# A change to a kernel

A Trainium2 kernel in raw Bass. Each change is traced through the code before it is run; then its result is given, and at the end why.

## The inputs

From the reference program:

~~~python
D_MODEL = 1024
BATCH = 1
SEQ = 256
DEPTH = 2
N_MIXERS = 4
ALPHA = (2 * DEPTH) ** 0.25
BETA = (8 * DEPTH) ** -0.25
LN_EPS = 1e-5
ML_HEADS = 4
ML_DV = D_MODEL // ML_HEADS
ML_DK = ML_DV // 2
ML_CHUNK = 64
ML_IN = 2 * ML_HEADS * ML_DK + 2 * D_MODEL + 4 * ML_HEADS
GLA_HEADS = 4
GLA_DK = D_MODEL // 2 // GLA_HEADS
GLA_DV = D_MODEL // GLA_HEADS
GLA_RANK = 16
GLA_TAU = 16.0
GLA_CHUNK = 32
GLA_IN = 2 * GLA_HEADS * GLA_DK + 2 * D_MODEL + 2 * GLA_RANK
LRU_WIDTH = D_MODEL
LRU_BLOCKS = 4
LRU_BW = LRU_WIDTH // LRU_BLOCKS
CONV_WIDTH = 4
LRU_C = 8.0
LRU_IN = 2 * LRU_WIDTH
MLA_HEADS = 8
MLA_NOPE = 128
MLA_ROPE = 64
MLA_DV = 128
MLA_Q_RANK = 384
MLA_KV_RANK = 256
MLA_IN = MLA_Q_RANK + MLA_KV_RANK + MLA_ROPE
ROPE_THETA = 10000.0
Q_BLOCK = 128
N_EXPERTS = 16
EXPERT_FF = 1024
CAPACITY_FACTOR = 2
N_MLSTM = (DEPTH - 0 + N_MIXERS - 1) // N_MIXERS
N_GLA = (DEPTH - 1 + N_MIXERS - 1) // N_MIXERS
N_LRU = (DEPTH - 2 + N_MIXERS - 1) // N_MIXERS
DEPTH_2 = 1
def setup_inputs(seed=0):
    out = dict(first_inputs(seed))
    for name, value in second_inputs(seed + 1).items():
        if name != "x":
            out[name + "_2"] = value
    return out
def setup_inputs(seed=0):
    import zlib
    import numpy as np
    out = dict(_drawn_inputs(seed))
    spreads = {}
    factors = {'mlstm_norm_g': 8.0,
     'gla_gate_b': 5.401,
     'gla_norm_g': 8.0,
     'attn_norm_2': 7.44,
     'ffn_norm_2': 3.907,
     'conv_b_2': 3.917,
     'final_norm_2': 2.865}
    for name, (base, spread) in spreads.items():
        noise = np.random.default_rng([zlib.crc32(name.encode()), seed]).standard_normal(out[name].shape)
        drawn = base * np.exp(spread * noise) if base else spread * noise
        out[name] = __import__('jax').numpy.asarray(drawn.astype(out[name].dtype))
    for name, factor in factors.items():
        out[name] = (out[name] * factor).astype(out[name].dtype)
    return out
~~~

## The kernel

This version passes the check below. Parts that the changes do not touch are left out, as marked.

~~~python
import math
from contextlib import ExitStack
import numpy as np
import concourse.bass as bass
from concourse import mybir
ALU = mybir.AluOpType
ACT = mybir.ActivationFunctionType
AX = mybir.AxisListType
F32 = mybir.dt.float32
U8 = mybir.dt.uint8
P = 128
S = 256
TT = S // P
D = 1024
KC = D // P
# ... lines 16 to 20 left out
H = 4
DK = 128
DV = 256
# ... lines 24 to 26 left out
E = 16
# ... lines 28 to 30 left out
AH = 16
# ... lines 32 to 34 left out
FF = 2816
FB = FF // P
UPT = FF // S
# ... lines 38 to 40 left out
T_MLSTM = 0
T_MOE = [8, 112]
T_GLA = 104
T_QKV = 208
T_WO = 214
# ... lines 46 to 49 left out
WROW = 3 * P
# ... lines 51 to 58 left out
    slots, before, held = [], [], []
    last = {s: None for s in range(SLOTS)}
    for n in range(T_DOWN + N_DOWN):
        layer = next((i for i, base in enumerate(T_MOE) if base <= n < base + E * TPE), None)
# ... lines 63 to 80 left out
        last[key] = n
    return slots, before, held
SLOT_OF, TILE_BEFORE, HELD_SLOTS = ring_plan()
def constants():
    i = np.arange(P)
    ident = np.eye(P, dtype=np.float32)
    flip = ident[::-1].copy()
    after = np.where(i[:, None] > i[None, :], BIG, 0).astype(np.float32)
    before = np.where(i[:, None] < i[None, :], BIG, 0).astype(np.float32)
# ... lines 90 to 107 left out
def build_in(nc, t, out, ctx):
    def sem(name):
        return ctx.enter_context(nc.semaphore(name))
    def sbuf(name, cols, dt=F32):
        return ctx.enter_context(nc.sbuf_tensor(name, [P, cols], dt))
    ring = sbuf("weight_ring", SLOTS * TILE)
    consts = sbuf("consts", 4 * P + CAP + DEPTH * E)
    ident = consts[:, 0:P]
# ... lines 116 to 128 left out
    ng_t = sbuf("head_gain", D)
    small = sbuf("small", 256)
    room = sbuf("phase_room", ROOM)
    x_tok = x_tok_t[:, :].rearrange("p (t d) -> p t d", t=TT)
    acc = acc_t[:, :].rearrange("p (t d) -> p t d", t=TT)
# ... lines 134 to 143 left out
    stats = small[:, 0:48].rearrange("p (n s) -> p n s", s=6)
# ... lines 145 to 148 left out
    qT = qkT_t[:, 0:H * S]
    kT = qkT_t[:, H * S:2 * H * S]
    v_aug = v_t.rearrange("p (t h w) -> p t h w", t=TT, w=VW)
    gate = gate_t.rearrange("p (t d) -> p t d", t=TT)
    gates_all = gate_t[:, 0:S]
    row_soft = mix_t[0:H, 40:552]
    row_m = mix_t[0:H, 552:1064]
    row_b = mix_t[0:H, 1064:1576]
    row_a = gb_t[0:H, 0:512]
    row_max = gb_t[0:H, 512:1024]
    wgate_t = mix_t[:, 3240 - 144:3240]
    wgate = wgate_t[:, 0:128].rearrange("p (k n) -> p k n", k=KC)
    decay = mix_t[:, 1704:1704 + 2 * 2 * 384].rearrange("p (b d n) -> p b d n", b=2, d=2)
# ... lines 162 to 167 stand in the diff
    b_cum = b_t.rearrange("p (n s) -> p n s", s=S)
    q_diff_t = mix_t[:, 2048:3072]
    wglr = b_t[:, 0:KC * 2 * RANK].rearrange("p (k n) -> p k n", k=KC)
# ... lines 171 to 182 left out
    ROUNDS, FIRST_ROUND = (4, 6), 8
# ... lines 184 to 209 left out
    bias_flip = acc_t[:, :].rearrange("p (b h n) -> p b h n", b=2, h=4)
# ... lines 211 to 235 left out
    def right_block(i, odd, half):
        rows = min(4, FB - 4 * i)
# ... lines 238 to 253 stand in the diff
    def tokens_sum(u, x):
        if SUMS_OF[u] == 4:
# ... lines 256 to 262 left out
    def product_done(eng, u, x, k=HALF - 1):
        if x == 4 or (x == 5 and u in OUTPUTS):
            eng.wait_ge(tile_used, T_BLOCK[u] + (1 if x == 5 else 2))
# ... lines 266 to 268 left out
    PS = [ctx.enter_context(nc.psum_tensor(f"bank{i}", [P, 512], F32)) for i in range(8)]
    bias_dram = nc.dram_tensor("bias_rows_dram", (AH, WROW), F32, kind="Internal")
# ... lines 271 to 273 left out
    tile_used = sem("tile_used")
# ... lines 275 to 281 left out
    gain_landed = sem("gain_landed")
    router_landed = sem("router_landed")
    ones_ready = sem("ones_ready")
    masks_ready = sem("masks_ready")
    tokens_ready = sem("tokens_ready")
    tr_done = sem("tr_done")
    tr_act, tr_dve = sem("tr_act"), sem("tr_dve")
# ... lines 289 to 295 stand in the diff
    dve_seq, act_seq = sem("dve_seq"), sem("act_seq")
# ... lines 297 to 304 left out
    gate_scalars = sem("gate_scalars")
    mb_done, scores_done = sem("mb_done"), sem("scores_done")
    spread_done = sem("spread_done")
# ... lines 308 to 314 stand in the diff
    z_done, z_ready, z_soft = sem("z_done"), sem("z_ready"), sem("z_soft")
# ... lines 316 to 341 left out
    relb_done, relb_copied, relb_stored = sem("relb_done"), sem("relb_copied"), sem("relb_stored")
    bias_landed = [sem("bias_landed0"), sem("bias_landed1")]
    s_done, max_done, probs_exp = sem("s_done"), sem("max_done"), sem("probs_exp")
# ... lines 345 to 349 left out
    taps_done, conv_done, ff_silu, ff_ready = sem("taps_done"), sem("conv_done"), sem("ff_silu"), sem("ff_ready")
    final_sum, final_square, final_total = sem("final_sum"), sem("final_square"), sem("final_total")
    blocks_summed, out_done, out_taken = sem("blocks_summed"), sem("out_done"), sem("out_taken")
# ... lines 353 to 367 left out
    def landings(n):
        twice = range(T_UP, T_DOWN)
# ... lines 370 to 375 stand in the diff
        def link(self, ins):
# ... lines 377 to 384 left out
    U_X0, U_Y0, U_M0, U_X1, U_Y1, U_M1, U_ATT, U_FFN, U_OUT = range(9)
    def tokens_count(use, tt):
# ... lines 387 to 394 stand in the diff
            return TT * LAYER_NORMS[3] + 2 * tt + (1 if n == LAYER_NORMS[3] else 2)
# ... lines 396 to 398 left out
    block = ctx.enter_context(nc.Block())
    @block.sync
    def _(sp):
        def free(n):
            if TILE_BEFORE[n] == HELD:
                sp.wait_ge(o_copied, AH // 2)
            elif TILE_BEFORE[n] is not None:
                sp.wait_ge(tile_used, TILE_BEFORE[n] + 1)
                if TILE_BEFORE[n] in [T_BLOCK[u] for u in OUTPUTS]:
                    sp.wait_ge(weights_summed[4], HALF * (T_BLOCK.index(TILE_BEFORE[n]) + 1))
            elif SLOT_OF[n] >= SLOTS:
                sp.wait_ge(tokens_ready, tokens_count(U_Y0 if n < T_GLA else U_Y1, TT - 1))
        def load(n, src, dst=None):
            free(n)
            sp.dma_start(slot(n) if dst is None else dst, src).then_inc(landed[SLOT_OF[n]], 16)
# ... lines 414 to 422 left out
        def experts(layer):
            ws = [t[w][layer].rearrange("e (p r k) n -> e r p (k n)", p=P, k=4)
                  for w in ("moe_w_gate", "moe_w_up", "moe_w_down")]
            for i in range(E * TPE):
                e, c = divmod(i, TPE)
                n, src = T_MOE[layer] + i, ws[c // 2][e, c % 2]
# ... lines 429 to 435 left out
                else:
                    dst, src = (x.rearrange("p (k n) -> p k n", k=4) for x in (slot(n), src))
# ... lines 438 to 440 left out
        for tt in range(TT):
# ... lines 442 to 460 left out
        for layer in range(DEPTH):
# ... lines 462 to 487 left out
        for i in range(2 * TT):
            tt, c = i // 2, slice(512 * (i % 2), 512 * (i % 2 + 1))
            sp.wait_ge(final_rows, i + 1)
            sp.dma_start(out[0, tt * P:(tt + 1) * P, c], acc[:, tt, c]).then_inc(out_landed, 16)
        sp.wait_ge(out_landed, 16 * 2 * TT)
    @block.gpsimd
    def _(pool):
        def row(dst, src, s):
            pool.dma_start(dst, src.partition_broadcast(P)).then_inc(s, 16)
# ... lines 497 to 503 left out
        nc.gpsimd.memset(rms_eps, RMS_EPS).then_inc(ones_ready, 1)
        nc.gpsimd.memset(v_aug[:, :, :, DV:VW], 1.0).then_inc(ones_ready, 1)
        nc.gpsimd.memset(bias_rows[:, S:WROW], BIG).then_inc(ones_ready, 1)
# ... lines 507 to 509 left out
        row(ng_t[:, :], t["mlstm_norm_g"][0], gain_landed)
        pool.wait_ge(small_landed[2], 16)
        nc.gpsimd.tensor_copy(level_masks[:, :], masks_f32).then_inc(masks_ready, 1)
# ... lines 513 to 520 stand in the diff
                last = nc.gpsimd.tensor_tensor(gate[:, i, c], gate[:, i, c], ng_t[:, c], ALU.mult)
            last.then_inc(gate_ready, 1)
        def first_weight_sums(u):
            for j in range(2):
                arrived(pool, T_BLOCK[u] + j)
            for k in range(HALF):
                a, b = weight_block(u, 0, 1)[:, k], weight_block(u, 0, 0)[:, k]
                nc.gpsimd.tensor_tensor(a, a, b, ALU.subtract).then_inc(weights_summed[1], 1)
        def last_weight_sums(u):
            for x, second in ((3, 0), (4, 1)):
                for k in range(HALF):
                    product_done(pool, u, x - 2)
                    pool.wait_ge(weights_summed[2], HALF * u + k + 1)
                    a, b = weight_block(u, 1, 1)[:, k], weight_block(u, second, 0)[:, k]
                    nc.gpsimd.tensor_tensor(b, a, b, ALU.subtract).then_inc(weights_summed[x], 1)
        def moe_small(layer, u_moe):
# ... lines 537 to 540 left out
            rows = [t["ln_g"][layer, 1], t["ln_b"][layer, 1], t["attn_norm_2"][0]]
            for i in range(ROUNDS[layer] // 2):
                pool.dma_start(norm_blocks[8 * i:8 * i + 8], rows[i].rearrange("(n p) -> n p", p=P)
# ... lines 544 to 552 stand in the diff
        moe_small(0, U_M0)
        pool.wait_ge(tile_used, T_GLA)
# ... lines 555 to 571 left out
        for i in range(4 * N_LEVELS):
# ... lines 573 to 575 left out
            to = diffs[key][x]
# ... lines 577 to 587 left out
        for part in (1, 2):
            output_gate(1, part)
        first_weight_sums(O_GLA)
        pool.wait_ge(gla_out, 2 * TT)
        norm_rows(t["ln_g"][1, 0], t["ln_b"][1, 0])
# ... lines 593 to 607 stand in the diff
        for j in range(3):
            pool.dma_start(conv_rows[:, j], t["conv_w_2"][0, j].rearrange("(n p) -> n p", p=P)
                           ).then_inc(small_landed[4], 16)
        pool.dma_start(conv_rows[:, 3], t["conv_b_2"][0].rearrange("(n p) -> n p", p=P)
# ... lines 612 to 617 stand in the diff
        bias_of(3)
        last_weight_sums(V_ATT)
        for u in (O_ATT, *UPS):
            first_weight_sums(u)
            last_weight_sums(u)
    @block.tensor
    def _(pe):
        mm = nc.tensor.matmul
        turn = nc.tensor.transpose
        def keep_busy(n, bank, left=consts[:, 0:P], right=consts[:, 0:S]):
            for _ in range(n):
                mm(bank[:, 0:right.shape[-1]], left, right, start=True, stop=True, skip_group_check=True)
        def turn_only(src, use, i):
# ... lines 631 to 635 left out
            for k in range(KC):
# ... lines 637 to 639 left out
                if k % 4 == 3:
                    last.then_inc(tr_done, 1)
# ... lines 642 to 650 left out
        def transposes(src, use, between=0):
            for i in range(TT):
                turn_only(src, use, i)
                if i == 0:
                    keep_busy(between, PS[3])
# ... lines 656 to 662 stand in the diff
            tt = p % 2
            for k in chunks:
                last = mm(bank[:, :], xT[:, k, tt * P:(tt + 1) * P], w[:, k, :],
                          start=(k == 0), stop=(k == KC - 1), skip_group_check=True)
            if chunks[-1] < KC - 1:
# ... lines 668 to 676 stand in the diff
                4: (tokens_block(1, 1), 1, 0)}[x]
            made = {4: 4, 5: 1, 6: 2, 7: 3}
# ... lines 679 to 692 stand in the diff
                if u in TURNED:
                    for c in range(4):
                        last = mm(bank[:, c * P:(c + 1) * P], w[:, k, c * P:(c + 1) * P], left[:, k],
                                  start=(first and c == 0), stop=(k == HALF - 1), skip_group_check=True)
                else:
                    last = mm(bank[:, :], left[:, k], w[:, k], start=first, stop=(k == HALF - 1),
                              skip_group_check=True)
                if x == 3 or k == HALF - 1:
                    if x == 4:
                        last.then_inc(tile_used, 1 if u in OUTPUTS else 2)
                    else:
                        last.then_inc(tile_used if x == 5 and u in OUTPUTS else out_done, 1)
        def block_project(u, use=None, src=acc):
# ... lines 706 to 718 left out
        def mlstm():
# ... lines 720 to 734 left out
            mm(PS[7][0:AH, 0:S], rel_T, dist_hot, start=True, stop=True).then_inc(relb_done, 1)
# ... lines 736 to 753 left out
            for c in range(4):
                for k in range(KC):
                    last = mm(PS[2 + c // 2][:, (c % 2) * S:(c % 2 + 1) * S], w[:, k, c * P:(c + 1) * P], xT[:, k, :],
                              start=(k == 0), stop=(k == KC - 1))
# ... lines 758 to 783 stand in the diff
                for s in range(TT):
# ... lines 785 to 796 stand in the diff
                        srcs = range(tt + 1) if d == 0 else range(tt, TT)
                        for s in srcs:
                            c = ((0, 2)[s] + tt - s if d == 0 else (0, 1)[s] + tt) * P
# ... lines 800 to 823 stand in the diff
            turn_only(x_tok, U_X1, 0)
            turned_bank(U_X1, 0)
            block_product(V_GLA, 1)
# ... lines 827 to 839 left out
            turn(PS[5][:, 0:8], gate_b_rows, ident[0:8, 0:8]).then_inc(glr_done, 1)
# ... lines 841 to 847 left out
            pe.wait_ge(out_taken, 9 * V_GLA + 6)
            for x in (1, 2):
                block_product(QK_GLA, x)
            pe.wait_ge(out_taken, 9 * V_GLA + 9)
            for x in (3, 6, 5, 7, 4):
                block_product(QK_GLA, x)
            def fill(first, last):
                while first < last:
# ... lines 856 to 863 stand in the diff
            pe.wait_ge(out_taken, 9 * QK_GLA + 9)
# ... lines 865 to 897 left out
        def moe(layer, use):
# ... lines 899 to 935 left out
            for e in range(E):
# ... lines 937 to 980 left out
                if 0 <= e - FIRST_ROUND < ROUNDS[layer]:
                    blocks = 4 * ROUNDS[layer]
                    pe.wait_ge(blocks_landed, 8 * sum(ROUNDS[:layer + 1]))
                    for i in range(4):
                        pick = 4 * (e - FIRST_ROUND) + i
# ... lines 986 to 1090 left out
        def ffn():
# ... lines 1092 to 1134 left out
            pe.wait_ge(out_taken, 9 * UPS[-1] + 6)
# ... lines 1136 to 1138 left out
            pe.wait_ge(out_taken, 9 * (UPS[-1] + 1))
# ... lines 1140 to 1156 left out
    def _(act):
# ... lines 1158 to 1160 left out
        def copy_turned(use, tt):
            for b in ((0, 1), (2,))[tt]:
                act.wait_ge(tr_done, 4 * use + b + 1)
                half = 4 * (b % 2)
                f(xT[:, half:half + 4, tt * P:(tt + 1) * P], PS[b][:, :].rearrange("p (k n) -> p k n", k=4), ACT.Copy
                  ).then_inc(tr_act, 1)
# ... lines 1167 to 1181 stand in the diff
            c = slice(tt * heads, (tt + 1) * heads)
            act.wait_ge(var_ready, var_count(norm, tt))
            f(deviation[:, c], meanvar[:, c, 1], ACT.Sqrt, bias=ln_eps).then_inc(root_done, 1)
        def scale_heads(layer, tt):
            m = TT * layer + tt
# ... lines 1187 to 1193 stand in the diff
            f(small[:, 250:251], ones[:, 0:1], ACT.Exp)
# ... lines 1195 to 1197 left out
        def mlstm():
            copy_transposes(U_X0)
            act.wait_ge(tile_used, T_MLSTM + 1)
# ... lines 1201 to 1204 left out
            f(bias_rows[:, 0:S], PS[7][0:AH, 0:S], ACT.Copy, scale=-1.0).then_inc(relb_copied, 1)
            act.wait_ge(gates_done, 1)
            f(gates_all, PS[4][:, 0:S], ACT.Identity, bias=gate_bias).then_inc(gates_biased, 1)
            act.wait_ge(gates_split, 1)
            link(f(row_soft, PS[6][0:H, :], ACT.Abs))
            link(f(row_soft, row_soft, ACT.Exp, scale=-1.0))
            f(row_soft, row_soft, ACT.Ln, bias=1.0).then_inc(gate_soft, 1)
            act.wait_ge(tile_used, T_MLSTM + 2)
# ... lines 1213 to 1218 stand in the diff
            for h in range(H):
# ... lines 1220 to 1224 left out
                own = w.rearrange("p d (c n) -> p d c n", c=3)[:, :, 0:3:2, :]
# ... lines 1226 to 1241 stand in the diff
            copy_turned(U_M0, 0)
            root(LAYER_NORMS[0], 1)
            exp_ahead()
        def gla():
            copy_turned(U_X1, 1)
            act.wait_ge(glr_done, 1)
            f(glrT, PS[4][:, 0:S], ACT.Copy).then_inc(glr_copied, 1)
            act.wait_ge(glr_done, 2)
            f(gate_b_cols, PS[5][:, 0:8], ACT.Copy).then_inc(glr_copied, 1)
# ... lines 1251 to 1254 left out
            for i in range(4 * N_LEVELS):
# ... lines 1256 to 1258 left out
                    act.wait_ge(scaled_done, i - 3)
# ... lines 1260 to 1269 stand in the diff
                copy_turned(U_Y1, tt)
# ... lines 1271 to 1274 left out
        def moe(layer, use):
            copy_turned(use, 1)
            act.wait_ge(logits_part, layer + 1)
            f(part_t, PS[0][:, 0:S], ACT.Copy).then_inc(logits_copied, 1)
# ... lines 1279 to 1289 left out
            for e in range(E):
# ... lines 1291 to 1299 left out
                f(silu_g, PS[2][:, 0:S], ACT.Silu).then_inc(silu_done, 1)
                act.wait_ge(turned, n + 2)
                act.wait_ge(comb_done, 2 * n + 1)
                f(selT, PS[2][:, S:2 * S], ACT.Copy).then_inc(turned_copied, 1)
# ... lines 1304 to 1321 left out
        def attention():
# ... lines 1323 to 1331 left out
            def weigh(pair):
                for h in (2 * pair, 2 * pair + 1):
                    exps(h)
# ... lines 1335 to 1363 left out
        def ffn():
# ... lines 1365 to 1370 left out
            for s, i in enumerate(CONV_ORDER):
# ... lines 1372 to 1377 left out
                for c in range(4):
                    n = 2 * i + c % 2 + FB * (c // 2)
                    src = PS[c // 2][:, (c % 2) * S:(c % 2 + 1) * S] if s == 0 else pre[s % 2][:, c]
                    f(conv[:, s % 2, c], src, ACT.Identity, scale=conv_cols[:, 2, n:n + 1],
                      bias=conv_cols[:, 3, n:n + 1]).then_inc(taps_done, 1)
                if s % 2 == 0:
                    for done in range(max(s - 1, 0), s + 1):
                        act.wait_ge(conv_done, done + 1)
                        f(conv[:, done % 2, 0:2], conv[:, done % 2, 0:2], ACT.Silu).then_inc(ff_silu, 1)
# ... lines 1387 to 1407 left out
    def _(dve):
# ... lines 1409 to 1411 left out
        def copy_transposes(use):
            dve.wait_ge(tr_done, 4 * use + 4)
# ... lines 1414 to 1422 stand in the diff
            dve.wait_ge(root_done, root_count(HEAD_NORMS[layer], tt))
            v.reciprocal(inv_spread[:, n0:n0 + H], deviation[:, n0:n0 + H]).then_inc(heads_inv, 1)
# ... lines 1425 to 1431 stand in the diff
            for j in rest:
                last = v.bn_stats(stats[:, 2 * tt + j], halves[j])
# ... lines 1434 to 1456 left out
        def left_and_right_sums(u):
            v.tensor_tensor(tokens_sum(u, 1), tokens_block(1, 0), tokens_block(1, 1), ALU.add).then_inc(blocks_summed, 1)
            dve.wait_ge(blocks_summed, 4 * SUMS_OF[u] + 1)
            v.tensor_tensor(tokens_sum(u, 2), tokens_sum(u, 1), tokens_block(0, 0), ALU.subtract).then_inc(blocks_summed, 1)
            dve.wait_ge(blocks_summed, 4 * SUMS_OF[u] + 2)
# ... lines 1462 to 1464 left out
        def second_weight_sums(u):
            for k in range(HALF):
                dve.wait_ge(weights_summed[1], HALF * u + k + 1)
                product_done(dve, u, 3, k)
                a, b = weight_block(u, 1, 1)[:, k], weight_block(u, 0, 1)[:, k]
                v.tensor_tensor(a, a, b, ALU.subtract).then_inc(weights_summed[2], 1)
        def stream(tt, j):
            return x_tok[:, tt, j * 512:(j + 1) * 512]
        def add_product(u, number, x, tt, j, scale=None, op=ALU.add):
            product_done(dve, u, x)
            if number > 1:
                dve.wait_ge(out_taken, 9 * u + number - 1)
            bank = PS[BLOCK_BANKS[u][x]]
# ... lines 1478 to 1481 left out
            last.then_inc(out_taken, 1)
        def take_value(u, number, x, tt, j, op=ALU.add):
            product_done(dve, u, x)
            if number > 1:
                dve.wait_ge(out_taken, 9 * u + number - 1)
            bank, tokens, scale = PS[BLOCK_BANKS[u][x]][:, :], slice(tt * P, (tt + 1) * P), None
            if u == V_ATT:
                to = av[:, tt, 512 * j:512 * (j + 1)]
            elif u in TURNED:
                bank = bank.rearrange("p (c n) -> p c n", n=P)
                if u == QK_GLA:
                    to = (kT if j else qT).rearrange("p (c n) -> p c n", n=S)[:, :, tokens]
                    scale = None if j else DK ** -0.5
                elif u in (QK_LOW, QK_HIGH):
                    at = 8 * j + 4 * (u - QK_LOW)
                    to = aqk[:, at:at + 4, tokens]
                    if j == 0:
# ... lines 1499 to 1504 stand in the diff
                last = v.tensor_copy(to, bank) if scale is None else v.tensor_scalar(to, bank, scale, None, ALU.mult)
            elif scale is None:
                last = v.tensor_tensor(to, to, bank, op)
            else:
                last = v.scalar_tensor_tensor(to, bank, scale if op == ALU.add else -scale, to, ALU.mult, ALU.add)
            last.then_inc(out_taken, 1)
# ... lines 1511 to 1515 left out
        def middle_values(u):
            take_value(u, 4, 6, 0, 1)
            take_value(u, 5, 5, 0, 1)
            take_value(u, 6, 5, 1, 1, None)
            take_value(u, 7, 7, 1, 1)
            take_value(u, 8, 7, 1, 0, None)
        def last_values(u):
            take_value(u, 9, 4, 1, 0, ALU.subtract)
        def residual_norm(use, u):
# ... lines 1525 to 1530 left out
            dve.wait_ge(out_taken, 9 * u + 2)
# ... lines 1532 to 1542 left out
            dve.wait_ge(out_taken, 9 * u + 9)
            layer_norm(use, 1, [stream(1, 0), stream(1, 1)], (0,))
        def mlstm():
            v.memset(xT_t[:, 0:S], 0.0).then_inc(zeros_ready, 1)
            copy_transposes(U_X0)
            dve.wait_ge(tile_used, T_MLSTM + 1)
# ... lines 1549 to 1555 left out
            dve.wait_ge(ones_ready, 1)
# ... lines 1557 to 1567 left out
            v.tensor_tensor(row_m, row_b, row_max, ALU.add).then_inc(gate_rows, 1)
# ... lines 1569 to 1571 left out
            left_and_right_sums(V_MLSTM)
# ... lines 1573 to 1580 stand in the diff
                    dve.wait_ge(num_done, h - 1)
                w = decay[:, h % 2]
                for d in range(2):
# ... lines 1584 to 1590 stand in the diff
            def weigh(h):
                dve.wait_ge(decay_done, h + 1)
                dve.wait_ge(scores_done, h + 1)
                w, sc = decay[:, h % 2], PS[6]
                for d, c, n, q in ((0, 0, 256, 0), (0, 256, 128, 384), (1, 0, 128, 0), (1, 128, 256, 256)):
                    last = v.tensor_tensor(w[:, d, c:c + n], w[:, d, c:c + n], sc[:, q:q + n], ALU.mult)
                last.then_inc(weights_done, 1)
            def take_head(h):
                dve.wait_ge(num_done, h + 1)
                for o in range(4):
                    last = v.tensor_reduce(den[:, o:o + 1], PS[o][:, DV:VW], AX.X, ALU.max,
                                           apply_absolute_value=True)
                link(last)
                floor = floor_cols.rearrange("p (d t h) -> p t d h", d=2, t=TT)[:, :, :, h]
                dens = den.rearrange("p (t d) -> p t d", t=TT)
# ... lines 1606 to 1640 stand in the diff
            copy_transposes(U_X1)
# ... lines 1642 to 1665 left out
            dve.wait_ge(out_taken, 9 * (QK_GLA + 1))
            def scale(m):
# ... lines 1668 to 1670 left out
                for w in range(2):
                    dve.wait_ge(decays_exp, 2 * m + w + 1)
                    c = w * H * S + 512 * x
                    v.tensor_tensor(qk_dec[:, w, 512 * x:512 * (x + 1)], qkT_t[:, c:c + 512],
                                    PS[4 + 2 * x + w][:, :], ALU.mult).then_inc(scaled_done, 1)
            def place(m):
# ... lines 1677 to 1680 left out
                src = PS[2 + x][:, :].rearrange("p (c h n) -> p c h n", c=TT, h=2)
# ... lines 1682 to 1724 left out
        def moe(layer, use):
# ... lines 1726 to 1735 left out
            work, pick, count = affT_t[0:E, :], picked_t[0:E, :], work_t[0:E, :]
# ... lines 1737 to 1930 left out
        def final_norm():
# ... lines 1932 to 1934 left out
            def add(tt, j, bank, op=ALU.add):
# ... lines 1936 to 2019 left out
~~~

## The check

Each version is built for the chip and then run in the instruction-level simulator with its race detector on. The run must end, and the outputs must be finite and agree with the reference within bounds. A version can fail by a data race, a semaphore race, a deadlock, NaN or inf, wrong values, a read of memory that it has not written, or a refusal by the build. The simulator fills memory that was never written with NaN and refuses most reads of bytes that still belong to an earlier tile.

## Change 1, to the kernel above

~~~diff
--- before.py
+++ after.py
@@ -162,6 +162,7 @@
     gate_bias = small[:, 80:81]
     a_cols = small[:, 96:112]
     floor_cols = small[:, 112:128]
+    max_cols = small[:, 160:176]
     den = small[:, 128:132]
     inv_den = small[:, 132:136]
     b_t = mix_t[:, 0:2 * H * S]
@@ -238,16 +239,17 @@
         w = ring[:, SLOT_OF[T_DOWN + i] * TILE:SLOT_OF[T_DOWN + i] * TILE + rows * D]
         return w.rearrange("p (k n) -> p k n", k=rows)[:, odd::2, 512 * half:512 * (half + 1)]
     STEPS = (1, 2, 3, 6, 5, 7, 4)
-    V_MLSTM, O_MLSTM, V_GLA, QK_GLA, O_GLA, QK_LOW, QK_HIGH, V_ATT, O_ATT = range(9)
-    UPS = range(9, 9 + UPT // 2)
-    T_BLOCK = (T_MLSTM + 2, T_MLSTM + 6, T_GLA, T_GLA + 2, T_GLA + 6, T_QKV, T_QKV + 2, T_QKV + 4, T_WO,
+    V_MLSTM, G_MLSTM, O_MLSTM, V_GLA, QK_GLA, O_GLA, QK_LOW, QK_HIGH, V_ATT, O_ATT = range(10)
+    UPS = range(10, 10 + UPT // 2)
+    T_BLOCK = (T_MLSTM + 2, T_MLSTM + 4, T_MLSTM + 6, T_GLA, T_GLA + 2, T_GLA + 6, T_QKV, T_QKV + 2, T_QKV + 4, T_WO,
                *range(T_UP + 1, T_DOWN, 2))
     OUTPUTS, TURNED = (O_MLSTM, O_GLA, O_ATT), (QK_GLA, QK_LOW, QK_HIGH, *UPS)
     HALF = KC // 2
     BLOCK_BANKS = [{1: a, 2: b, 3: c, 6: a, 5: d, 7: a, 4: b} for a, b, c, d in (
         (0, 1, 2, 3), (4, 5, 6, 7), (0, 1, 2, 3), (2, 3, 0, 1), (4, 5, 6, 7), (4, 5, 6, 7), (0, 1, 2, 3), (0, 1, 2, 3),
         (4, 5, 6, 7), *(((0, 1, 2, 3) if u % 2 == 0 else (4, 5, 6, 7)) for u in UPS))]
-    SUMS_OF = (0, 1, 2, 2, 3, 4, 4, 4, 5, *(6 for _ in UPS))
+    BLOCK_BANKS.insert(G_MLSTM, {1: 5, 2: 7, 3: 4, 6: 5, 5: 7, 7: 5, 4: 6})
+    SUMS_OF = (0, 0, 1, 2, 2, 3, 4, 4, 4, 5, *(6 for _ in UPS))
     sums_room = {2: gb_t[:, :]}
     def tokens_block(tt, second):
         return xT[:, HALF * second:HALF * (second + 1), tt * P:(tt + 1) * P]
@@ -289,7 +291,7 @@
     proj_act, proj_dve = sem("proj_act"), sem("proj_dve")
     piece_done = sem("piece_done")
     piece_out = sem("piece_out")
-    gate_ready = sem("gate_ready")
+    gate_act, gate_ready = sem("gate_act"), sem("gate_ready")
     var_ready = sem("var_ready")
     root_done = sem("root_done")
     x_sum = sem("x_sum")
@@ -308,7 +310,7 @@
     decay_done = sem("decay_done")
     weights_done = sem("weights_done")
     num_done = sem("num_done")
-    head_out = sem("head_out")
+    head_read = sem("head_read")
     heads_gated, heads_inv, heads_act = sem("heads_gated"), sem("heads_inv"), sem("heads_act")
     glr_done, glr_copied = sem("glr_done"), sem("glr_copied")
     glr_zero = sem("glr_zero")
@@ -370,6 +372,10 @@
         return 16 * sum(2 if m in twice else 1 for m in range(n + 1) if SLOT_OF[m] == SLOT_OF[n])
     def arrived(pe, n):
         pe.wait_ge(landed[SLOT_OF[n]], landings(n))
+    def spread_max(block):
+        return PS[4][:, block * P:(block + 1) * P]
+    def gated_head(layer, tt, h):
+        return PS[4 * layer + 2 * tt + h // 2][:, (h % 2) * DV:(h % 2 + 1) * DV]
     class Chain:
         def __init__(self, eng, s):
             self.eng, self.s, self.n = eng, s, 0
@@ -387,8 +393,6 @@
         if use == U_ATT:
             return TT * (use - 1) + 2 * (tt + 1)
         return TT * (use - 1 + (use >= U_ATT)) + tt + 1
-    def pieces_before(layer):
-        return 4 * layer
     HEAD_NORMS, LAYER_NORMS, RMS_NORMS = (0, 3), (1, 2, 4, 5), (6, 7, 8)
     def root_count(n, tt):
         if n in (LAYER_NORMS[3], RMS_NORMS[0]):
@@ -513,8 +517,14 @@
         pool.wait_ge(relb_copied, 1)
         pool.wait_ge(ones_ready, 3)
         pool.dma_start(bias_dram.ap(), bias_rows).then_inc(relb_stored, 16)
+        def first_output_gate(part):
+            pool.wait_ge(gain_landed, 16)
+            for n, (tt, j) in (((0, (0, 0)),), ((1, (0, 1)),), ((2, (1, 1)), (3, (1, 0))))[part]:
+                pool.wait_ge(gate_act, n + 1)
+                c = slice(512 * j, 512 * (j + 1))
+                nc.gpsimd.tensor_tensor(gate[:, tt, c], gate[:, tt, c], ng_t[:, c], ALU.mult).then_inc(gate_ready, 1)
         def output_gate(layer, part):
-            pool.wait_ge(piece_out, pieces_before(layer) + 2 + part)
+            pool.wait_ge(piece_out, 2 + part)
             pool.wait_ge(gain_landed, 16 * (layer + 1))
             c = slice(512 * min(part, 1), 512 * min(part, 1) + 512)
             for i in (range(TT) if part == 0 else (part - 1,)):
@@ -544,9 +554,11 @@
                                ).then_inc(blocks_landed, 16)
         first_weight_sums(V_MLSTM)
         last_weight_sums(V_MLSTM)
+        first_weight_sums(G_MLSTM)
+        last_weight_sums(G_MLSTM)
+        for part in range(3):
+            first_output_gate(part)
         first_weight_sums(O_MLSTM)
-        for part in range(3):
-            output_gate(0, part)
         pool.wait_ge(weights_done, H)
         norm_rows(t["ln_g"][0, 0], t["ln_b"][0, 0])
         last_weight_sums(O_MLSTM)
@@ -593,15 +605,6 @@
         last_weight_sums(O_GLA)
         moe_small(1, U_M1)
         first_weight_sums(QK_LOW)
-        def bias_of(g):
-            if g >= 2:
-                pool.wait_ge(max_done, 4 * (g - 1))
-            src = bass.AP(bias_dram, 4 * g * WROW, [[1, P], [WROW, 4], [1, S]])
-            pool.dma_start(bias_flip[:, g % 2], src).then_inc(bias_landed[g % 2], 16)
-        pool.wait_ge(relb_stored, 16)
-        pool.wait_ge(tr_done, 4 * (U_ATT + 1))
-        for g in range(2):
-            bias_of(g)
         last_weight_sums(QK_LOW)
         first_weight_sums(QK_HIGH)
         pool.wait_ge(tokens_ready, tokens_count(U_ATT, TT - 1))
@@ -612,6 +615,15 @@
                        ).then_inc(small_landed[4], 16)
         row(ng_t[:, :], t["final_norm_2"], gain_landed)
         row(bias_row, t["ffn_norm_2"][0], rows_landed)
+        pool.wait_ge(relb_stored, 16)
+        pool.wait_ge(tr_done, 4 * (U_ATT + 1))
+        def bias_of(g):
+            if g >= 2:
+                pool.wait_ge(max_done, 4 * (g - 1))
+            src = bass.AP(bias_dram, 4 * g * WROW, [[1, P], [WROW, 4], [1, S]])
+            pool.dma_start(bias_flip[:, g % 2], src).then_inc(bias_landed[g % 2], 16)
+        for g in range(2):
+            bias_of(g)
         last_weight_sums(QK_HIGH)
         bias_of(2)
         first_weight_sums(V_ATT)
@@ -656,7 +668,7 @@
         def projected(i):
             pe.wait_ge(proj_act, i + 1)
             pe.wait_ge(proj_dve, i + 1)
-        def piece(layer, n, p, bank, chunks=range(KC)):
+        def piece(n, p, bank, chunks=range(KC)):
             if p % 2 == 0 and chunks[0] == 0:
                 arrived(pe, n)
             w = slot(n).rearrange("p (k n) -> p k n", k=KC)
@@ -668,9 +680,9 @@
                 return
             last.then_inc(piece_done, 1)
             if p % 2 == 1:
-                pe.wait_ge(piece_done, pieces_before(layer) + p + 1)
+                pe.wait_ge(piece_done, p + 1)
                 pe.sem_inc(tile_used, 1)
-        def block_product(u, x):
+        def block_product(u, x, chunks=range(HALF)):
             left, second, columns = {
                 1: (tokens_block(0, 0), 0, 0), 2: (tokens_block(0, 1), 1, 0), 3: (tokens_sum(u, 4), 1, 1),
                 6: (tokens_sum(u, 2), 1, 1), 5: (tokens_sum(u, 1), 0, 1), 7: (tokens_sum(u, 3), 0, 0),
@@ -679,14 +691,18 @@
             w = weight_block(u, second, columns)
             if x in (1, 2, 3):
                 arrived(pe, T_BLOCK[u] + (1 - columns if u in OUTPUTS else columns))
+            if u == O_MLSTM and x in (2, 3):
+                pe.wait_ge(out_taken, 9 * G_MLSTM + (8 if x == 2 else 9))
             if x == 3:
                 pe.wait_ge(blocks_summed, 4 * SUMS_OF[u] + 3)
             elif x == 6:
                 pe.wait_ge(out_taken, 9 * u + 1)
+            elif x == 5 and u == G_MLSTM:
+                pe.wait_ge(out_taken, 9 * u + 2)
             elif x == 7:
                 pe.wait_ge(blocks_summed, 4 * SUMS_OF[u] + 4)
                 pe.wait_ge(out_taken, 9 * u + 4)
-            for k in range(HALF):
+            for k in chunks:
                 if x in made:
                     pe.wait_ge(weights_summed[made[x]], HALF * u + k + 1)
                 bank, first = PS[BLOCK_BANKS[u][x]], x not in (6, 7) and k == 0
@@ -758,26 +774,22 @@
             last.then_inc(tile_used, 1)
             pe.wait_ge(gate_rows, 1)
             pe.wait_ge(relb_copied, 1)
-            for q, rows in enumerate((row_a, row_m)):
+            for q, rows in enumerate((row_a, row_m, row_max)):
                 for d in range(2):
                     for tt in range(TT):
                         c = ((q * 2 + d) * 2 + tt) * H
                         last = turn(PS[7][:, c:c + H], rows[:, d * S + tt * P:d * S + (tt + 1) * P],
                                     ident[0:H, 0:H])
             last.then_inc(gate_columns, 1)
-            block_product(V_MLSTM, 1)
-            block_product(V_MLSTM, 2)
-            projected(1)
-            for x in (3, 6, 5, 7, 4):
-                block_product(V_MLSTM, x)
-            pe.wait_ge(gate_scalars, 1)
-            pe.wait_ge(ones_ready, 3)
             def head_scores(h):
                 if h >= 1:
                     pe.wait_ge(decay_done, h)
-                pick = ident[0:H, h:h + 1].to_broadcast([H, P])
+                if h == 3:
+                    pe.wait_ge(out_taken, 9 * G_MLSTM + 3)
                 for d in range(2):
-                    last = mm(PS[4][:, d * S:(d + 1) * S], pick, row_max[:, d * S:(d + 1) * S], start=True, stop=True)
+                    for tt in range(TT):
+                        c = (2 * d + tt) * H + h
+                        last = turn(spread_max(2 * d + tt), max_cols[:, c:c + 1].to_broadcast([P, P]), ident)
                 last.then_inc(mb_done, 1)
                 if h >= 1:
                     pe.wait_ge(weights_done, h)
@@ -785,12 +797,22 @@
                     last = mm(PS[6][:, s * S:(s + 1) * S], kT[:, h * S + s * P:h * S + (s + 1) * P],
                               qT[:, h * S:(h + 1) * S], start=True, stop=True)
                 last.then_inc(scores_done, 1)
+            block_product(V_MLSTM, 1)
+            block_product(V_MLSTM, 2)
+            projected(1)
+            for x in (3, 6, 5):
+                block_product(V_MLSTM, x)
+            pe.wait_ge(gate_scalars, 1)
+            head_scores(0)
+            for x in (7, 4):
+                block_product(V_MLSTM, x)
+            pe.wait_ge(ones_ready, 3)
             def head_sums(h):
                 pe.wait_ge(weights_done, h + 1)
                 if h == 0:
                     pe.wait_ge(out_taken, 9 * (V_MLSTM + 1))
                 if h >= 1:
-                    pe.wait_ge(head_out, h)
+                    pe.wait_ge(head_read, h)
                 w = decay[:, h % 2]
                 for tt in range(TT):
                     for d in range(2):
@@ -800,24 +822,24 @@
                             last = mm(PS[2 * tt + d][:, 0:VW], w[:, d, c:c + P], v_aug[:, s, h, :],
                                       start=(s == srcs[0]), stop=(s == srcs[-1]))
                 last.then_inc(num_done, 1)
-            def gate_piece(p, first, last):
-                if p >= 2 and first == 0:
-                    pe.wait_ge(piece_out, p - 1)
-                piece(0, T_MLSTM + 4 + p // 2, p, PS[5 + 2 * (p % 2)], range(first, last))
-            for h in range(H):
-                head_scores(h)
-                if h == 0:
-                    gate_piece(0, 0, 6)
-                elif h == 1:
-                    gate_piece(0, 6, KC)
-                    gate_piece(1, 0, 5)
-                elif h == 2:
-                    gate_piece(1, 5, KC)
-                    gate_piece(2, 0, 3)
-                else:
-                    gate_piece(2, 3, KC)
-                head_sums(h)
-            gate_piece(3, 0, KC)
+            head_sums(0)
+            head_scores(1)
+            block_product(G_MLSTM, 1)
+            block_product(G_MLSTM, 2, range(2))
+            head_sums(1)
+            head_scores(2)
+            block_product(G_MLSTM, 2, range(2, HALF))
+            pe.wait_ge(decay_done, 3)
+            block_product(G_MLSTM, 3)
+            head_sums(2)
+            head_scores(3)
+            block_product(G_MLSTM, 6)
+            block_product(G_MLSTM, 5, range(2))
+            head_sums(3)
+            block_product(G_MLSTM, 5, range(2, HALF))
+            block_product(G_MLSTM, 7)
+            block_product(G_MLSTM, 4)
+            pe.wait_ge(out_taken, 9 * G_MLSTM + 3)
             block_project(O_MLSTM, U_Y0)
         def gla():
             keep_busy(4, PS[0])
@@ -856,8 +878,8 @@
                     n, k = first // KC, first % KC
                     stop = min(KC, k + last - first)
                     if k == 0 and n >= 2:
-                        pe.wait_ge(piece_out, pieces_before(1) + n - 1)
-                    piece(1, T_GLA + 4 + n // 2, n, PS[n % 2], range(k, stop))
+                        pe.wait_ge(piece_out, n - 1)
+                    piece(T_GLA + 4 + n // 2, n, PS[n % 2], range(k, stop))
                     first += stop - k
             pe.wait_ge(out_taken, 9 * QK_GLA + 6)
             fill(0, 3)
@@ -1167,15 +1189,15 @@
         def copy_transposes(use):
             for tt in range(TT):
                 copy_turned(use, tt)
-        def take_gate(first, n, bank, fn):
-            act.wait_ge(piece_done, first + n + 1)
+        def take_gate(n, bank, fn):
+            act.wait_ge(piece_done, n + 1)
             c = slice((n // 2) * 512, (n // 2 + 1) * 512)
             if n == 0:
                 f(gate[:, 0, c], bank[:, :], ACT.Copy).then_inc(piece_out, 1)
             elif n >= 2:
                 f(gate[:, n % 2, c], bank[:, :], fn).then_inc(piece_out, 1)
             else:
-                act.wait_ge(piece_out, first + n)
+                act.wait_ge(piece_out, n)
                 f(gate[:, 0, c], gate[:, 0, c], fn)
                 f(gate[:, 1, c], bank[:, :], fn).then_inc(piece_out, 1)
         def root(norm, tt, heads=1):
@@ -1187,7 +1209,7 @@
             act.wait_ge(heads_gated, m + 1)
             act.wait_ge(heads_inv, m + 1)
             for h in range(H // 2, H):
-                last = f(acc[:, tt, h * DV:(h + 1) * DV], PS[5 + 2 * tt][:, (h % 2) * DV:(h % 2 + 1) * DV], ACT.Identity,
+                last = f(acc[:, tt, h * DV:(h + 1) * DV], gated_head(layer, tt, h), ACT.Identity,
                          scale=inv_spread[:, tt * H + h:tt * H + h + 1])
             last.then_inc(heads_act, 1)
         def exp_ahead():
@@ -1213,6 +1235,7 @@
             f(kT[:, 0:512], PS[2][:, :], ACT.Copy).then_inc(proj_act, 1)
             act.wait_ge(gate_columns, 1)
             f(a_cols, PS[7][:, 0:16], ACT.Copy)
+            f(max_cols, PS[7][:, 32:48], ACT.Copy)
             link(f(floor_cols, PS[7][:, 16:32], ACT.Exp, scale=-1.0))
             act.sem_inc(gate_scalars, 1)
             act.wait_ge(relb_stored, 16)
@@ -1226,16 +1249,20 @@
                 f(own, own, ACT.Exp, scale=-1.0)
                 for d in range(2):
                     col = (3 * d) * H + h
-                    last = f(w[:, d, P:2 * P], PS[4][:, (1 + d) * P:(2 + d) * P], ACT.Exp,
+                    last = f(w[:, d, P:2 * P], spread_max(1 + d), ACT.Exp,
                              bias=a_cols[:, col:col + 1], scale=-1.0)
                 last.then_inc(decay_done, 1)
-                if h >= 1:
-                    n = h - 1
-                    take_gate(pieces_before(0), n, PS[5 + 2 * (n % 2)], ACT.Sigmoid)
+            def squash(n, tt, j):
+                act.wait_ge(out_taken, 9 * G_MLSTM + n)
+                g = gate[:, tt, 512 * j:512 * (j + 1)]
+                f(g, g, ACT.Sigmoid).then_inc(gate_act, 1)
+            squash(2, 0, 0)
+            squash(5, 0, 1)
             roots(HEAD_NORMS[0], H)
             scale_heads(0, 0)
-            take_gate(pieces_before(0), 3, PS[7], ACT.Sigmoid)
+            squash(7, 1, 1)
             copy_turned(U_Y0, 0)
+            squash(9, 1, 0)
             scale_heads(0, 1)
             copy_turned(U_Y0, 1)
             root(LAYER_NORMS[0], 0)
@@ -1260,10 +1287,10 @@
                 f(PS[4 + 2 * x + key][:, :], diffs[key][x], ACT.Exp, scale=1.0 / GLA_TAU).then_inc(decays_exp, 1)
                 if i in (4 * 2 + 3, 4 * 4 + 3):
                     n = i // 8 - 1
-                    take_gate(pieces_before(1), n, PS[n], ACT.Silu)
+                    take_gate(n, PS[n], ACT.Silu)
             act.wait_ge(decays_exp, 4 * N_LEVELS)
             for n in (2, 3):
-                take_gate(pieces_before(1), n, PS[n % 2], ACT.Silu)
+                take_gate(n, PS[n % 2], ACT.Silu)
             for tt in range(TT):
                 root(HEAD_NORMS[1], tt, H)
                 scale_heads(1, tt)
@@ -1414,9 +1441,10 @@
             v.tensor_copy(xT[:, 4:8, P:S], PS[3][:, :].rearrange("p (k n) -> p k n", k=4)).then_inc(tr_dve, 1)
         def head_norm(layer, tt, src):
             n0, m = tt * H, TT * layer + tt
-            dve.wait_ge(gate_ready, 3 * layer + 2 + tt)
-            for h in range(H):
-                last = v.scalar_tensor_tensor(PS[4 + 2 * tt + h // 2][:, (h % 2) * DV:(h % 2 + 1) * DV], src(h),
+            for h in (2, 3, 0, 1) if tt else range(H):
+                if h % 2 == 0:
+                    dve.wait_ge(gate_ready, (4 - h // 2 if tt else 1 + h // 2) if layer == 0 else 4 + 2 + tt)
+                last = v.scalar_tensor_tensor(gated_head(layer, tt, h), src(h),
                                               meanvar[:, n0 + h, 0:1], gate[:, tt, h * DV:(h + 1) * DV],
                                               ALU.subtract, ALU.mult)
             last.then_inc(heads_gated, 1)
@@ -1425,7 +1453,7 @@
             dve.wait_ge(heads_gated, m + 1)
             dve.wait_ge(heads_inv, m + 1)
             for h in range(H // 2):
-                last = v.tensor_scalar(acc[:, tt, h * DV:(h + 1) * DV], PS[4 + 2 * tt][:, h * DV:(h + 1) * DV],
+                last = v.tensor_scalar(acc[:, tt, h * DV:(h + 1) * DV], gated_head(layer, tt, h),
                                        inv_spread[:, n0 + h:n0 + h + 1], None, ALU.mult)
             last.then_inc(tokens_ready, 1)
         def layer_moments(tt, halves, rest):
@@ -1499,6 +1527,8 @@
                         to, scale = to[:, :, ::-1], -AD ** -0.5
                 else:
                     to = pre[j][:, :, tokens]
+            elif u == G_MLSTM:
+                to = gate[:, tt, 512 * j:512 * (j + 1)]
             else:
                 to, bank = v_aug[:, tt, 2 * j:2 * (j + 1), 0:DV], bank.rearrange("p (h w) -> p h w", w=DV)
             if op is None:
@@ -1573,8 +1603,8 @@
             dve.wait_ge(tile_used, T_MLSTM + 2)
             v.tensor_copy(kT[:, 512:1024], PS[3][:, :]).then_inc(proj_dve, 1)
             first_values(V_MLSTM)
-            middle_values(V_MLSTM)
-            last_values(V_MLSTM)
+            for n, x, tt, j, op in ((4, 6, 0, 1, ALU.add), (5, 5, 0, 1, ALU.add), (6, 5, 1, 1, None)):
+                take_value(V_MLSTM, n, x, tt, j, op)
             def spread(h):
                 dve.wait_ge(mb_done, h + 1)
                 if h >= 2:
@@ -1584,7 +1614,7 @@
                     for s in range(TT):
                         col = (d * 2 + s) * H + h
                         last = v.scalar_tensor_tensor(w[:, d, 2 * s * P:(2 * s + 1) * P],
-                                                      PS[4][:, (2 * d + s) * P:(2 * d + s + 1) * P],
+                                                      spread_max(2 * d + s),
                                                       a_cols[:, col:col + 1], mask_before if d else mask_after,
                                                       ALU.subtract, ALU.max)
                 last.then_inc(spread_done, 1)
@@ -1606,35 +1636,57 @@
                 link(v.tensor_tensor(dens, dens, floor, ALU.max))
                 link(v.reciprocal(inv_den, den))
                 for tt in range(TT):
-                    last = v.tensor_scalar(acc[:, tt, h * DV:(h + 1) * DV], PS[2 * tt][:, 0:DV],
+                    last = v.tensor_scalar(head(tt, h), PS[2 * tt][:, 0:DV],
                                            inv_den[:, 2 * tt:2 * tt + 1], None, ALU.mult)
                 link(last)
                 for tt in range(TT):
-                    last = v.scalar_tensor_tensor(acc[:, tt, h * DV:(h + 1) * DV], PS[2 * tt + 1][:, 0:DV],
-                                                  inv_den[:, 2 * tt + 1:2 * tt + 2], acc[:, tt, h * DV:(h + 1) * DV],
+                    last = v.scalar_tensor_tensor(head(tt, h), PS[2 * tt + 1][:, 0:DV],
+                                                  inv_den[:, 2 * tt + 1:2 * tt + 2], head(tt, h),
                                                   ALU.mult, ALU.add)
-                last.then_inc(head_out, 1)
-                dve.wait_ge(head_out, h + 1)
+                last.then_inc(head_read, 1)
+            def head_moments(h):
+                dve.wait_ge(head_read, h + 1)
                 for tt in range(TT):
-                    last = v.bn_stats(stats[:, tt * H + h], acc[:, tt, h * DV:(h + 1) * DV])
+                    last = v.bn_stats(stats[:, tt * H + h], head(tt, h))
                 link(last)
                 for tt in range(TT):
                     last = v.bn_aggr(meanvar[:, tt * H + h], stats[:, tt * H + h])
                 if h == H - 1:
                     last.then_inc(var_ready, 2)
+            def head(tt, h):
+                return (kT if tt else qT)[:, h * S:(h + 1) * S]
             dve.wait_ge(gate_scalars, 1)
             dve.wait_ge(const_landed, 16)
             spread(0)
-            for h in range(H):
-                weigh(h)
-                if h + 1 < H:
-                    spread(h + 1)
+            take_value(V_MLSTM, 7, 7, 1, 1)
+            take_value(V_MLSTM, 8, 7, 1, 0, None)
+            weigh(0)
+            last_values(V_MLSTM)
+            for h in range(H - 1):
+                spread(h + 1)
                 take_head(h)
+                weigh(h + 1)
+                if h == 0:
+                    head_moments(0)
+                    take_value(G_MLSTM, 1, 1, 0, 0, None)
+                elif h == 1:
+                    take_value(G_MLSTM, 2, 2, 0, 0)
+                    take_value(G_MLSTM, 3, 3, 0, 1, None)
+                    second_weight_sums(G_MLSTM)
+                else:
+                    head_moments(1)
+                    head_moments(2)
+                    take_value(G_MLSTM, 4, 6, 0, 1)
+            take_head(H - 1)
+            take_value(G_MLSTM, 5, 5, 0, 1)
+            head_moments(H - 1)
+            take_value(G_MLSTM, 6, 5, 1, 1, None)
             dve.wait_ge(var_ready, 2)
-            for tt in range(TT):
-                if tt == 1:
-                    dve.wait_ge(piece_out, 4)
-                head_norm(0, tt, lambda h: acc[:, tt, h * DV:(h + 1) * DV])
+            head_norm(0, 0, lambda h: head(0, h))
+            take_value(G_MLSTM, 7, 7, 1, 1)
+            take_value(G_MLSTM, 8, 7, 1, 0, None)
+            last_values(G_MLSTM)
+            head_norm(0, 1, lambda h: head(1, h))
             copy_transposes(U_Y0)
             residual_norm(0, O_MLSTM)
         def gla():
~~~

### Trace

1. Hunks, in order.
- `max_cols = small[:, 160:176]` is new.
- `G_MLSTM` becomes unit 1 and all later units shift by one. `UPS` becomes `range(10, 15)`. `T_BLOCK`, `BLOCK_BANKS` (by insert) and `SUMS_OF` grow.
- Semaphores: `gate_act` added, `head_out` becomes `head_read`; the helper `pieces_before` is removed.
- Helpers `spread_max` (PS4) and `gated_head` (layer 0 in PS0-3, layer 1 in PS4-7).
- Pool: `first_output_gate`, new weight sums for G, bias DMAs moved later.
- PE: row-max columns turned, head scores by broadcast transposes, G products between heads, waits for O_MLSTM.
- ACT: `squash` replaces the layer-0 `take_gate`; `scale_heads` uses `gated_head`.
- DVE: heads go to qT/kT, moments deferred, G values taken into `gate`, `head_norm` order changed.

2. Row maxima. `c = ((q*2+d)*2+tt)*H` with q=2 gives PS7 columns 32..47, copied by `f(max_cols, PS[7][:, 32:48], ACT.Copy)` before `gate_scalars`. The reader takes column (2d+tt)*4+h, the same layout. The transpose of a [P,P] broadcast column gives every output partition the 128 maxima, as the old `pick` matmul did. PE waits `gate_scalars, 1` before `head_scores(0)`. Whether columns 160:176 of `small` are otherwise free is in left-out lines.

3. G banks: {1:5, 2:7, 3:4, 6:5, 5:7, 7:5, 4:6}. Products 6 and 7 accumulate onto bank 5, where product 1 began. Product 5 reuses bank 7 after `out_taken` 9+2. Product 3 uses bank 4 after `decay_done, 3`, so both readers of head 2's spread are finished. Head 3's spread returns to bank 4 only after `out_taken, 9 * G_MLSTM + 3`. Product 4 uses bank 6 after `head_sums(3)` has waited for `weights_done` 4. Closed.

4. Is there a cycle in the head loop? V: DVE takes 1..6 and then `spread(0)`; PE issues head_scores(0) after products 3, 6, 5, then 7 and 4. DVE takes 7 and 8, weighs head 0, takes 9; `head_sums(0)` waits for 9. Trip h=0: spread(1) needs scores(1), issued after sums(0); weigh(1) follows, then G value 1. Trip h=1: spread(2) and take_head(1) are fed by sums(1) and scores(2); weigh(2), then values 2 and 3. PE's scores(3) needs `weights_done` 3 and `out_taken` 12, both produced in this trip. Trip h=2: spread(3), take_head(2), weigh(3), value 4 from product 6, issued after scores(3). Tail: head_sums(3), values 5 and 6. No cycle.

5. Split products: `block_product(G_MLSTM, 2, range(2))` and then `range(2, HALF)`. `first` is true only at k=0, and the increment comes at k=3 only. Product 5 is the same. The interleaved head products use other banks, so the zero regions that the Trainium skill's PSUM page describes are not shared.

6. Do the heads overwrite live qT/kT? `head(tt, h)` writes columns h*S..(h+1)*S after `num_done` h+1. Head h's score matmuls precede those sums, and later heads read other columns. `head_sums(h)` waits for `head_read` h before reusing PS0-3. Closed.

7. Gate values: (0,0) is complete at 2, (0,1) at 5, (1,1) at 7, (1,0) at 9, which match `squash(2,0,0)`, `(5,0,1)`, `(7,1,1)`, `(9,1,0)`. The pool multiplies in the same order, so `gate_ready` is 1, 2, 3, 4. `head_norm(0,0)` waits for 1 and 2; tt=1 visits h=2 with a wait of 3 and h=0 with 4. Layer 1 waits for 6 and 7, and its increments run 5, 6, 7. The layer-1 piece counters now start at zero, and layer 0 no longer increments them.

8. Can `squash(9,1,0)` behind `copy_turned(U_Y0, 0)` lock? The turn needs tokens of tt=0, made by head_norm(0,0), which needs only gates 1 and 2. PE reaches the turn after G product 4, fed by the pool sums issued before `first_output_gate`. Then ACT squashes, the pool multiplies and head_norm(0,1) proceeds. No lock.

9. Where are group 0's token sums? The room is left out. If it is acc with sums 1 and 2 in its first half, tt=0 scaling follows value 6 (products 6 and 5 finished), and tt=1 scaling follows value 9 (product 7 finished). That would be safe. The visible lines do not contradict the lifetime, but the room itself remains unseen.

10. Gated heads in PS0/PS1 are written after take_head(3), and in PS2/PS3 later by the same DVE. The transposes of U_Y0 follow the scaling of each tt. O_MLSTM: bank 4 follows `weights_done` 4, for which `head_sums(3)` has waited, bank 5 (product 2) follows G+8, bank 6 (product 3) follows G+9, and bank 7 is free at G+6. Closed.

11. The bias DMAs move later on the pool queue, with their `relb_stored` and `tr_done` waits. `bias_landed` is only produced later, and nothing printed between them depends on it. Closed.

12. Renumbering of UPS. The generator is still `((0, 1, 2, 3) if u % 2 == 0 else (4, 5, 6, 7)) for u in UPS`. Before, u=9 gave (4..7), u=10 (0..3), and the last, u=13, (4..7). Now u=10 gives (0..3), u=11 (4..7), and the last, u=14, (0..3). The insert at index 1 moves entries 1..8 correctly but does not restore this parity. Every UPS block has exchanged its bank half.

13. Does that matter? T_BLOCK begins at `T_UP + 1`, so tile T_UP is projected alone. ACT reads it by `src = PS[c // 2][:, (c % 2) * S:(c % 2 + 1) * S] if s == 0 else pre[s % 2][:, c]`, from literal banks 0 and 1. The first pair block formerly wrote banks 4 and 5 while 0 and 1 were being read. Now product 1 writes PS0 and product 2 writes PS1. `block_product` itself waits only for `arrived(...)` at x=1 and 2, which orders nothing against those ACT reads. A wait in PE's ffn would be needed, and those lines are left out and unchanged; they were written for a first block in 4..7.

14. At the other end, `pe.wait_ge(out_taken, 9 * UPS[-1] + 6)` and later `9 * (UPS[-1] + 1)` release the last block's banks in two steps. Those were 6 and 7, then 4 and 5; they are now 2 and 3, then 0 and 1. Down products placed with literal banks 4..7 would meet the half that u=13 used, whose values those waits also cover. Their banks are left out.

15. Weighing: the mLSTM part closes on its counts. The leading fault is the flipped parity: PE writes PS0/PS1 for unit 10 against ACT reads of tile T_UP in the same banks, with no printed ordering. The Trainium skill's PSUM page says that two engines on one bank and quadrant collide. The forecast is a data race in the feed-forward part, tempered by the hidden waits.

Verdict before the run: it fails with a data race (chance of passing: 36 in 100).

### Result

The version failed with a data race.

~~~text
PsumBankConflict: PSUM bank conflict (core 0): Activation READ(bank0) and the earlier PE WRITE(bank0) both use PSUM bank 0, partitions 0-31, and nothing orders them: the earlier instruction is PE instruction #4173 and engine Activation is only synchronized with PE instructions through #4162.
Prior Instruction I-6286 :  PE Matmult out=[dt.float32@bank0_set+256:[[512, 128], [1, 128]]] in=[dt.float32@xT_set+512:[[2048, 128], [1, 128]], dt.float32@weight_ring_set+21760:[[36864, 128], [1, 128]]] start_tensor_calc=False stop_tensor_calc=False tile_size=(128, 128) tile_position=(0, 0) 
Current Instruction I-7807 : ACT Activation wait:S[tile_used]>=217 out=[dt.float32@phase_room_set+5632:[[9392, 128], [1, 256]]] in=[dt.float32@bank0_set:[[512, 128], [1, 256]], dt.float32@phase_room_set+7812:[[9392, 128], [1, 1]], dt.float32@phase_room_set+7768:[[9392, 128], [1, 1]], 0] func=ActivationFunctionType.Identity  update:S[taps_done]++1
~~~

## Trying a fix

Steps 12 and 13 found this fault. PE #4173 writes bank 0 at bytes from 256 elements on, through weight_ring, while Activation's `taps_done` read of `PS[c // 2]` at `s == 0` knows PE only through #4162. Restoring the banks that `UPS` had, by an odd test, also puts the banks of step 14 back.

~~~diff
--- before.py
+++ after.py
@@ -248,5 +248,5 @@
     BLOCK_BANKS = [{1: a, 2: b, 3: c, 6: a, 5: d, 7: a, 4: b} for a, b, c, d in (
         (0, 1, 2, 3), (4, 5, 6, 7), (0, 1, 2, 3), (2, 3, 0, 1), (4, 5, 6, 7), (4, 5, 6, 7), (0, 1, 2, 3), (0, 1, 2, 3),
-        (4, 5, 6, 7), *(((0, 1, 2, 3) if u % 2 == 0 else (4, 5, 6, 7)) for u in UPS))]
+        (4, 5, 6, 7), *(((0, 1, 2, 3) if u % 2 else (4, 5, 6, 7)) for u in UPS))]
     BLOCK_BANKS.insert(G_MLSTM, {1: 5, 2: 7, 3: 4, 6: 5, 5: 7, 7: 5, 4: 6})
     SUMS_OF = (0, 0, 1, 2, 2, 3, 4, 4, 4, 5, *(6 for _ in UPS))
~~~

Units 10 to 14 get banks 4..7, 0..3, 4..7, 0..3, 4..7 again, as units 9 to 13 had before the change, so the first pair block leaves banks 0 and 1 to the ACT reads and the last block fits the unchanged waits on `UPS[-1]`. No count or space changes. The risk is another use of unit parity in left-out lines, or an mLSTM fault that the simulator had not yet reached. Chance of passing: 85 in 100.

The patched version passed the check.

The run confirms that the whole kernel with the restored alternation passes, so neither a count nor a second fault stopped it; the patched version was not run on a chip. The patch cures the fault: it moves the `UPS` products to other banks and adds no wait. It gives up no part of the change and no overlap. The printed code shows no other place that needs it.

## Why change 1 failed

The deciding rule is on the Trainium skill's PSUM page: two engines on one bank and quadrant must be ordered, whichever columns they touch. Before the change no wait was needed here, because the first pair block used other banks than the literal ones. The message names no unit, but the write at column 256 of bank 0 with `xT_set+512` as an input is `c = 2`, `k = 2` of product 1 of a turned unit. The patch that removes the fault changes only the banks of `UPS`, and unit 10 is the first of them. A chip is exposed too: overlap raises `PSUM_COLLISION`, and products overwriting values still to be read would corrupt them.

The trace in hindsight. Steps 12 and 13 decided it, and they hold. Step 13 left PE's waits in ffn open; the message closes that doubt, since it names the PE write as the earlier of the two, so PE issued it without waiting for that Activation read. Step 14's second fault rested on left-out banks of the down products. No run showed a fault there, and the patched version restores the old bank half. Steps 2 and 9 rested on unseen room; the pass in the simulator raises no objection to either.

To carry over. When a unit is inserted into a numbered list, recompute every expression that takes the parity of that number, and compare the resulting PSUM banks with readers that name banks literally.
